# Order and depth of weight prefetch around the memory key/value product in phase 1

A Trainium2 kernel in Tile, reviewed for correctness before it was run.

## The reference

~~~python
import jax, jax.numpy as jnp
from jax import lax
import numpy as np
D_MODEL = 1024
BATCH = 1
SEQ = 2048
DEPTH = 1
GRID_W = 64
MEM_TOKENS = 256
MLSTM_HEADS = 4
MLSTM_QK_DIM = 64
MLSTM_V_DIM = 128
MLSTM_CHUNK = 64
MLSTM_CONV = 5
NA_HEADS = 8
NA_HEAD_DIM = 32
NA_WIN_ROWS = 8
NA_WIN_COLS = 16
MEM_HEADS = 4
MEM_HEAD_DIM = 64
N_BRANCH = 3
D_FF = 4 * D_MODEL
EPS = 1e-6
MLSTM_QK_W = MLSTM_HEADS * MLSTM_QK_DIM
MLSTM_V_W = MLSTM_HEADS * MLSTM_V_DIM
NA_W = NA_HEADS * NA_HEAD_DIM
MEM_W = MEM_HEADS * MEM_HEAD_DIM
IN_SPLITS = (2 * MLSTM_QK_W, MLSTM_V_W, MLSTM_V_W, 2 * MLSTM_HEADS, 2 * MLSTM_HEADS,
             3 * NA_W, MEM_W, N_BRANCH * D_MODEL)
D_IN = sum(IN_SPLITS)
kernel_name = 'hybrid_mlstm_natten_memxattn_block'
def rmsnorm(x, g):
    xf = x.astype(jnp.float32)
    y = xf * lax.rsqrt(jnp.mean(xf * xf, axis=-1, keepdims=True) + EPS)
    return (y * g.astype(jnp.float32)).astype(x.dtype)
def short_conv(x, w, b):
    c = x.shape[-1]
    y = lax.conv_general_dilated(
        x, w[:, None, :].astype(x.dtype), window_strides=(1,),
        padding=[(MLSTM_CONV // 2, MLSTM_CONV // 2)],
        dimension_numbers=('NWC', 'WIO', 'NWC'), feature_group_count=c)
    return y + b.astype(x.dtype)
def _mlstm_chunk_step(carry, inp):
    c_st, n_st, m_st = carry
    q, k, v, ig, lf = inp
    L = q.shape[-2]
    tril = jnp.tril(jnp.ones((L, L), dtype=bool))
    b = jnp.cumsum(lf, axis=-1)
    d_log = jnp.where(tril, b[..., :, None] - b[..., None, :] + ig[..., None, :], -jnp.inf)
    inter = b + m_st[..., None]
    m_t = jnp.maximum(inter, jnp.max(d_log, axis=-1))
    s = jnp.einsum('bhtd,bhsd->bhts', q, k) * jnp.exp(d_log - m_t[..., None])
    w_inter = jnp.exp(inter - m_t)
    num = (jnp.einsum('bhts,bhsv->bhtv', s, v)
           + w_inter[..., None] * jnp.einsum('bhvd,bhtd->bhtv', c_st, q))
    den = jnp.sum(s, axis=-1) + w_inter * jnp.einsum('bhd,bhtd->bht', n_st, q)
    h = num / jnp.maximum(jnp.abs(den), jnp.exp(-m_t))[..., None]
    b_last = b[..., -1]
    w_log = b_last[..., None] - b + ig
    m_new = jnp.maximum(b_last + m_st, jnp.max(w_log, axis=-1))
    decay = jnp.exp(b_last + m_st - m_new)
    ws = jnp.exp(w_log - m_new[..., None])
    c_new = decay[..., None, None] * c_st + jnp.einsum('bhs,bhsv,bhsd->bhvd', ws, v, k)
    n_new = decay[..., None] * n_st + jnp.einsum('bhs,bhsd->bhd', ws, k)
    return (c_new, n_new, m_new), h
def mlstm_chunkwise(q, k, v, ig, lf):
    bsz, s, nh, dk = q.shape
    dv = v.shape[-1]
    nc = s // MLSTM_CHUNK
    def chunks(a):
        a = a.reshape((bsz, nc, MLSTM_CHUNK, nh) + a.shape[3:])
        return jnp.swapaxes(jnp.moveaxis(a, 1, 0), 2, 3)
    init = (jnp.zeros((bsz, nh, dv, dk), jnp.float32),
            jnp.zeros((bsz, nh, dk), jnp.float32),
            jnp.full((bsz, nh), -jnp.inf, jnp.float32))
    _, hs = lax.scan(_mlstm_chunk_step, init,
                     (chunks(q), chunks(k), chunks(v), chunks(ig), chunks(lf)))
    return jnp.swapaxes(jnp.moveaxis(hs, 0, 1), 2, 3).reshape(bsz, s, nh, dv)
def neighbourhood_attention(q, k, v, rpb):
    bsz, s, nh, dh = q.shape
    rows = s // GRID_W
    win_r = min(NA_WIN_ROWS, rows)
    grid = lambda a: a.reshape(bsz, rows, GRID_W, nh, dh)
    qg, kg, vg = grid(q), grid(k), grid(v)
    row_start = jnp.clip(jnp.arange(rows) - win_r // 2, 0, rows - win_r)
    cols = jnp.arange(GRID_W)
    col_idx = (jnp.clip(cols - NA_WIN_COLS // 2, 0, GRID_W - NA_WIN_COLS)[:, None]
               + jnp.arange(NA_WIN_COLS))
    col_off = col_idx - cols[:, None] + (NA_WIN_COLS - 1)
    def one_row(r):
        rs = row_start[r]
        q_row = lax.dynamic_index_in_dim(qg, r, axis=1, keepdims=False)
        k_win = lax.dynamic_slice_in_dim(kg, rs, win_r, axis=1)[:, :, col_idx]
        v_win = lax.dynamic_slice_in_dim(vg, rs, win_r, axis=1)[:, :, col_idx]
        row_off = rs + jnp.arange(win_r) - r + (NA_WIN_ROWS - 1)
        bias = rpb[:, row_off[None, :, None], col_off[:, None, :]]
        sc = (jnp.einsum('bchd,bicjhd->bhcij', q_row, k_win).astype(jnp.float32)
              + bias.astype(jnp.float32)[None])
        p = jax.nn.softmax(sc.reshape(bsz, nh, GRID_W, win_r * NA_WIN_COLS), axis=-1)
        p = p.reshape(sc.shape).astype(v.dtype)
        return jnp.einsum('bhcij,bicjhd->bchd', p, v_win)
    out = lax.map(one_row, jnp.arange(rows))
    return jnp.moveaxis(out, 0, 1).reshape(bsz, s, nh * dh)
def memory_cross_attention(q, mem_n, w_mem_kv, g_mem_q, g_mem_k):
    bsz, s, _ = q.shape
    m = mem_n.shape[1]
    k, v = jnp.split(mem_n @ w_mem_kv, 2, axis=-1)
    q = rmsnorm(q.reshape(bsz, s, MEM_HEADS, MEM_HEAD_DIM), g_mem_q) * (MEM_HEAD_DIM ** -0.5)
    k = rmsnorm(k.reshape(bsz, m, MEM_HEADS, MEM_HEAD_DIM), g_mem_k)
    v = v.reshape(bsz, m, MEM_HEADS, MEM_HEAD_DIM)
    sc = jnp.einsum('bshd,bmhd->bhsm', q, k).astype(jnp.float32)
    p = jax.nn.softmax(sc, axis=-1).astype(v.dtype)
    return jnp.einsum('bhsm,bmhd->bshd', p, v).reshape(bsz, s, MEM_W)
def hybrid_layer(x, mem, g_mix, w_in, conv_w, conv_b, b_igate, b_fgate, g_mlstm, w_proj_mlstm,
                 g_na_q, g_na_k, rpb, w_proj_na, g_mem, w_mem_kv, g_mem_q, g_mem_k,
                 w_proj_mem, w_out, g_ffn, w_up, w_down):
    bsz, s, _ = x.shape
    h = rmsnorm(x, g_mix)
    z = h @ w_in
    split_idx = np.cumsum(np.array(IN_SPLITS))[:-1]
    qk_m, v_m, o_m, i_pre, f_pre, qkv_na, q_mem, gate_pre = jnp.split(z, split_idx, axis=-1)
    qk_m = jax.nn.silu(short_conv(qk_m, conv_w, conv_b))
    q_m, k_m = jnp.split(qk_m, 2, axis=-1)
    q_m = q_m.reshape(bsz, s, MLSTM_HEADS, MLSTM_QK_DIM).astype(jnp.float32) * (MLSTM_QK_DIM ** -0.5)
    k_m = k_m.reshape(bsz, s, MLSTM_HEADS, MLSTM_QK_DIM).astype(jnp.float32)
    vv = v_m.reshape(bsz, s, MLSTM_HEADS, MLSTM_V_DIM).astype(jnp.float32)
    i_log = i_pre.reshape(bsz, s, 2, MLSTM_HEADS).astype(jnp.float32) + b_igate.astype(jnp.float32)
    f_log = jax.nn.log_sigmoid(f_pre.reshape(bsz, s, 2, MLSTM_HEADS).astype(jnp.float32)
                               + b_fgate.astype(jnp.float32))
    flip = lambda a: jnp.flip(a, axis=1)
    h_fwd = mlstm_chunkwise(q_m, k_m, vv, i_log[:, :, 0], f_log[:, :, 0])
    h_bwd = flip(mlstm_chunkwise(flip(q_m), flip(k_m), flip(vv),
                                 flip(i_log[:, :, 1]), flip(f_log[:, :, 1])))
    h_m = rmsnorm(h_fwd + h_bwd, g_mlstm.reshape(MLSTM_HEADS, MLSTM_V_DIM))
    h_m = (h_m.reshape(bsz, s, MLSTM_V_W) * jax.nn.sigmoid(o_m.astype(jnp.float32))).astype(x.dtype)
    q_na, k_na, v_na = jnp.split(qkv_na.reshape(bsz, s, 3, NA_HEADS, NA_HEAD_DIM), 3, axis=2)
    q_na = rmsnorm(q_na[:, :, 0], g_na_q) * (NA_HEAD_DIM ** -0.5)
    k_na = rmsnorm(k_na[:, :, 0], g_na_k)
    h_na = neighbourhood_attention(q_na, k_na, v_na[:, :, 0], rpb)
    h_mem = memory_cross_attention(q_mem, rmsnorm(mem, g_mem), w_mem_kv, g_mem_q, g_mem_k)
    gates = jax.nn.sigmoid(gate_pre).reshape(bsz, s, N_BRANCH, D_MODEL)
    y = (gates[:, :, 0] * (h_m @ w_proj_mlstm)
         + gates[:, :, 1] * (h_na @ w_proj_na)
         + gates[:, :, 2] * (h_mem @ w_proj_mem))
    x = x + y @ w_out
    u = rmsnorm(x, g_ffn) @ w_up
    return x + jnp.square(jax.nn.relu(u)) @ w_down
def setup_inputs(seed: int = 0) -> dict:
    key = jax.random.key(seed)
    ks = jax.random.split(key, 24)
    nrm = lambda k, shape, scale: jax.random.normal(k, shape, jnp.float32) * scale
    gain = lambda k, shape: 1.0 + 0.1 * jax.random.normal(k, shape, jnp.float32)
    L = DEPTH
    f_bias = (jnp.linspace(3.0, 6.0, MLSTM_HEADS, dtype=jnp.float32)[None, None, :]
              + nrm(ks[8], (L, 2, MLSTM_HEADS), 0.1))
    return {
        'x': nrm(ks[0], (BATCH, SEQ, D_MODEL), 1.0),
        'mem': nrm(ks[1], (BATCH, MEM_TOKENS, D_MODEL), 1.0),
        'g_mix': gain(ks[2], (L, D_MODEL)),
        'w_in': nrm(ks[3], (L, D_MODEL, D_IN), D_MODEL ** -0.5),
        'conv_w': nrm(ks[4], (L, MLSTM_CONV, 2 * MLSTM_QK_W), MLSTM_CONV ** -0.5),
        'conv_b': nrm(ks[5], (L, 2 * MLSTM_QK_W), 0.02),
        'b_igate': nrm(ks[6], (L, 2, MLSTM_HEADS), 0.1),
        'b_fgate': f_bias,
        'g_mlstm': gain(ks[7], (L, MLSTM_V_W)),
        'w_proj_mlstm': nrm(ks[9], (L, MLSTM_V_W, D_MODEL), MLSTM_V_W ** -0.5),
        'g_na_q': gain(ks[10], (L, NA_HEAD_DIM)),
        'g_na_k': gain(ks[11], (L, NA_HEAD_DIM)),
        'rpb': nrm(ks[12], (L, NA_HEADS, 2 * NA_WIN_ROWS - 1, 2 * NA_WIN_COLS - 1), 0.1),
        'w_proj_na': nrm(ks[13], (L, NA_W, D_MODEL), NA_W ** -0.5),
        'g_mem': gain(ks[14], (L, D_MODEL)),
        'w_mem_kv': nrm(ks[15], (L, D_MODEL, 2 * MEM_W), D_MODEL ** -0.5),
        'g_mem_q': gain(ks[16], (L, MEM_HEAD_DIM)),
        'g_mem_k': gain(ks[17], (L, MEM_HEAD_DIM)),
        'w_proj_mem': nrm(ks[18], (L, MEM_W, D_MODEL), MEM_W ** -0.5),
        'w_out': nrm(ks[19], (L, D_MODEL, D_MODEL), D_MODEL ** -0.5),
        'g_ffn': gain(ks[20], (L, D_MODEL)),
        'w_up': nrm(ks[21], (L, D_MODEL, D_FF), D_MODEL ** -0.5),
        'w_down': nrm(ks[22], (L, D_FF, D_MODEL), D_FF ** -0.5),
    }
def reference(x, mem, g_mix, w_in, conv_w, conv_b, b_igate, b_fgate, g_mlstm, w_proj_mlstm,
              g_na_q, g_na_k, rpb, w_proj_na, g_mem, w_mem_kv, g_mem_q, g_mem_k,
              w_proj_mem, w_out, g_ffn, w_up, w_down):
    for l in range(DEPTH):
        x = hybrid_layer(x, mem, g_mix[l], w_in[l], conv_w[l], conv_b[l], b_igate[l], b_fgate[l],
                         g_mlstm[l], w_proj_mlstm[l], g_na_q[l], g_na_k[l], rpb[l], w_proj_na[l],
                         g_mem[l], w_mem_kv[l], g_mem_q[l], g_mem_k[l], w_proj_mem[l], w_out[l],
                         g_ffn[l], w_up[l], w_down[l])
    return x
_drawn_inputs = setup_inputs
def setup_inputs(seed=0):
    import zlib
    import numpy as np
    out = dict(_drawn_inputs(seed))
    spreads = {}
    factors = {'conv_b': 32.004,
     'b_igate': 64.0,
     'g_na_q': 6.629,
     'g_na_k': 6.582,
     'rpb': 28.737,
     'g_mem': 6.754,
     'g_mem_q': 8.0,
     'g_mem_k': 8.0,
     'g_mlstm': 7.255}
    for name, (base, spread) in spreads.items():
        noise = np.random.default_rng([zlib.crc32(name.encode()), seed]).standard_normal(out[name].shape)
        drawn = base * np.exp(spread * noise) if base else spread * noise
        out[name] = __import__('jax').numpy.asarray(drawn.astype(out[name].dtype))
    for name, factor in factors.items():
        out[name] = (out[name] * factor).astype(out[name].dtype)
    return out
~~~

## The kernel before

This version passed the check below.

Parts that the change does not touch are left out, as marked.

~~~python
import contextlib
import functools
import numpy as np
import concourse.bass as bass
from concourse import mybir
F32 = mybir.dt.float32
F32R = mybir.dt.float32r
BF16 = mybir.dt.bfloat16
AF = mybir.ActivationFunctionType
ALU = mybir.AluOpType
AX = mybir.AxisListType
PSUM = bass.MemoryType.PSUM
DRAM = bass.MemoryType.DRAM
D = 1024
S = 2048
TB = 512
LOW, LATER, LATER_A, SOON = 100, 60, 60, 40
START_2, ROWS_2 = 20, 8
ALONE = 6
CUT = 384
PAD = 256
EV = {1: 2, 2: 2, 3: 8}
XT = 2
PREP_V = 2
MEM_T, MEM_R = 6, 3
NA_LATER, NA_VALUES = 5, 3
NAB = 4
LATER_3 = 4
STORE = 'sync'
ORDER_0 = (2, 3, 0, 1)
WSP, WRAW, AHEAD = 5, 3, 5
NB = S // TB
SCRATCH = 1024
EPS = 1e-6
NEG = -1e30
FF = 4096
ROWS, GW = 32, 64
GATES_1, GATES_2 = [2, 3], [1, 0]
SPILL = [0, 1]
NA_RATE = {0: 1, 1: 1, 2: 1, 3: 2}
# ... lines 41 to 63 left out
class Body:
    def __init__(self, tc, a):
        self.tc, self.nc, self.a = tc, tc.nc, a
        self.n = 0
        self.later, self.ahead = LATER, AHEAD
        self.streams, self.qkq, self.memq, self.aux_end = [], [], [], False
        self.na_ready, self.na_end, self.na_rate, self.tk = [], False, 1, 0
        self.na_v, self.na_vfree, self.scored, self.na_keys = [], 2, False, {}
        self.jobs, self.out, self.split = [], (), ()
        self.wplan, self.wready = self.plan(), []
    def t(self, tag, shape, bufs, dt=F32):
        self.n += 1
        return self.p_a.tile(list(shape), dt, name=f"{tag}_{self.n}", tag=tag, bufs=bufs)
# ... lines 77 to 80 left out
    def ps(self, tag, shape=(128, 512)):
        self.n += 1
        return self.p_ps.tile(list(shape), F32, name=f"{tag}_{self.n}", tag=tag, padded_shape=[128, 512] if len(shape) == 2 else None)
    def tick(self):
        f = self.jobs.pop(0) if self.jobs else None
        if f:
            f()
        with self.queued(self.out):
            for g in list(self.streams):
                try:
                    next(g)
# ... lines 92 to 111 left out
    def plan(self):
        u = unit_index()
        self.down = u["down"]
        out = list(u["w_mem_kv"])
        for b in range(NB):
            for n in ("naqk", "qk", "navm", "v"):
# ... lines 118 to 124 left out
    def fetch(self, parts=1):
# ... lines 126 to 132 left out
        raw = self.p_w.tile([128, 1056], F32, name=f"wr_{self.n}", tag="wraw", bufs=WRAW)
        w = self.p_ws.tile([128, 2112], F32R, name=f"ws_{self.n}", tag="wsp", bufs=WSP)
        first = self.a["w_units"].shape[0]
        n = 1024 if i < first else 1056
        raw = raw[:, :n]
        w = w[:, :2 * n].rearrange("p (k l c) -> p l k c", k=nk, l=2)
        src = self.a["w_units"][i] if i < first else self.a["w_navm"][i - first]
        raw, src = (x.rearrange("p (k c) -> p k c", k=nk) for x in (raw, src))
        prio = self.tc.cur_priority
# ... lines 142 to 145 left out
        for k0 in range(0, nk, nk // parts):
            ks = slice(k0, k0 + nk // parts)
            s = nc.scalar.activation(w[:, 0, ks], raw[:, ks], AF.Copy)
            v = nc.vector.tensor_tensor(w[:, 1, ks], raw[:, ks], w[:, 0, ks].bitcast(F32), ALU.subtract)
        self.split = s.ins, v.ins
        self.tc.cur_priority -= self.later
        self.wready.append(w)
    def fetch_sums(self, i0, i1):
        nc = self.nc
        raw, ops = [], {}
        for i in (i0, i1):
            self.n += 1
            r = self.p_w.tile([128, 1056], F32, name=f"wr_{self.n}", tag="wraw", bufs=WRAW)[:, :1024]
# ... lines 159 to 161 left out
        for names in (("a11", "s2"), ("s1", "s3"), ("a12", "a22"), ("s4",)):
            self.n += 1
            w = self.p_ws.tile([128, 2112], F32R, name=f"ws_{self.n}", tag="wsp", bufs=WSP)
# ... lines 165 to 167 left out
        self.tc.cur_priority = prio + self.later
        def split(name, src):
            hi, lo = ops[name]
            nc.scalar.activation(hi, src, AF.Copy)
            nc.vector.tensor_tensor(lo, src, hi.bitcast(F32), ALU.subtract)
        split("a11", a11)
        split("a22", a22)
        split("a12", a12)
        nc.vector.tensor_tensor(a22, a21, a22, ALU.add)
        nc.vector.tensor_tensor(a21, a11, a21, ALU.subtract)
        nc.vector.tensor_tensor(a11, a22, a11, ALU.subtract)
        split("s2", a11)
        split("s1", a22)
        split("s3", a21)
        nc.vector.tensor_tensor(a12, a12, a11, ALU.subtract)
        split("s4", a12)
        self.tc.cur_priority -= self.later
        return {x: tuple(y.rearrange("p (k c) -> p k c", k=4) for y in ops[x]) for x in ops}
    def take(self, n=4):
        size = lambda: sum(4 if isinstance(w, dict) else 1 for w in self.wready)
        while (len(self.wready) < n or size() < n + self.ahead) and self.wplan:
            self.fetch()
        w, self.wready = self.wready[:n], self.wready[n:]
        return w
    def mm3(self, out, lhs, rhs, first, last, more=False):
        mm = self.nc.tensor.matmul
        if more:
            mm = functools.partial(mm, skip_group_check=True)
        mm(out, lhs[0], rhs[0], start=first, stop=False)
        mm(out, lhs[0], rhs[1], start=False, stop=False)
        mm(out, lhs[1], rhs[0], start=False, stop=last)
    def run(self):
        tc = self.tc
        with tc.tile_pool(name="ws", bufs=1) as self.p_ws, \
             tc.tile_pool(name="h", bufs=1) as self.p_h, \
             tc.tile_pool(name="w", bufs=1) as self.p_w, \
             tc.tile_pool(name="c", bufs=1) as self.p_c, \
             tc.tile_pool(name="dr", bufs=1, space=DRAM) as self.p_d:
# ... lines 206 to 208 left out
    def pad(self, pool, n):
        self.n += 1
        self.nc.vector.memset(pool.tile([128, n // 4], F32, name=f"pad_{self.n}"), 0.0)
    def psum(self, fn, **bufs):
        with self.tc.tile_pool(name="ps" + fn.__name__, bufs=1, space=PSUM) as pool:
            self.p_ps = PsPool(pool, bufs)
            fn()
    def phases(self):
# ... lines 217 to 219 left out
        with tc.tile_pool(name="x", bufs=1) as self.p_x, \
             tc.tile_pool(name="p1", bufs=1) as self.p_a:
            self.ev_bufs = EV[1]
            self.psum(self.phase_1, mm=2, tr=3, mx=3)
        with tc.tile_pool(name="b", bufs=1) as self.p_b:
            self.pad(self.p_b, PAD)
            with tc.tile_pool(name="p2", bufs=1) as self.p_a:
                self.ev_bufs = EV[2]
                self.psum(self.phase_2, mm=2, pn=2, mx=4)
            with tc.tile_pool(name="p3", bufs=1) as self.p_a:
                self.ev_bufs = EV[3]
                self.psum(self.phase_3, mm=8)
    def consts(self):
        nc, a = self.nc, self.a
        ct = lambda name, shape, dt=F32: self.p_c.tile(shape, dt, name=name)
# ... lines 235 to 243 left out
    def scratch(self):
        d = lambda name, shape, dt=F32: self.p_d.tile(shape, dt, name=name)
# ... lines 246 to 269 left out
    def rstd(self, ss, n, tag, factor=1.0):
# ... lines 271 to 273 left out
        r = self.sm_pool(tag).tile([128, k], F32, name=f"rs_{self.n}", tag="rs" + tag, bufs=4)
# ... lines 275 to 277 left out
    def small(self, k, tag):
        self.n += 1
        return self.sm_pool(tag).tile([128, k], F32, name=f"sm_{self.n}", tag=f"sm{tag}{k}", bufs=9 if k < 16 else 6)
    def sm_pool(self, tag):
        return self.p_a if tag == "l" else self.p_c
    def prep(self, xt, out, junk):
        nc = self.nc
        ss = self.small(1, "x")
        self.square = nc.scalar.activation(junk, xt, AF.Square, accum_out=ss).ins,
        r = self.rstd(ss, D, "x")
        nc.vector.tensor_scalar(out, xt, r, None, ALU.mult)
    def trans_part(self, xh, dst, t, g):
        nc = self.nc
# ... lines 291 to 293 left out
        for j in range(4):
# ... lines 295 to 298 left out
            v = nc.vector.scalar_tensor_tensor(lo, p[:, j], gain, hi.bitcast(F32), ALU.mult, ALU.subtract)
        self.turned = s.ins, v.ins
    def trans(self, xh, dst, t, later=0):
        jobs = [lambda g=g: self.trans_part(xh[:, g * 512:g * 512 + 512], dst, t, g) for g in range(2)]
        if later:
            self.jobs += [None] * (later - len(self.jobs) - 1) + jobs
        else:
            for f in jobs:
                f()
    def load_norm(self, src, xt=None):
        if xt is None:
            xt = self.x_tile(src)
        else:
            self.nc.sync.dma_start(xt, src)
        self.prep(xt, xt, self.t("ev", [128, D], EV[1], BF16))
        return xt
    def phase_1(self):
        nc, a = self.nc, self.a
        p_a = self.p_a
        nc.scalar.activation(p_a.tile([128, 16], F32, name="warm"), self.mhalf, AF.Exp)
        self.xorder = [(0, t) for t in ORDER_0] + [(b, t) for b in range(1, NB) for t in range(4)]
        self.xhs = []
        self.hT = self.p_h.tile([128, 2, 8, TB], F32R, name="hT", tag="hT", bufs=1)
        self.streams = [self.unit_stream(self.qkq, [(1, 3)]), self.unit_stream(self.memq, [(3,), (3,)]), self.na_stream()]
        self.mem_setup()
        self.bif = p_a.tile([16, 1], F32, name="bif")
        nc.sync.dma_start(self.bif, a["b_if"])
        cw = p_a.tile([128, 4, 6], F32, name="cw")
        nc.sync.dma_start(cw, a["conv_wb"])
        self.cw = p_a.tile([128, 4, 6], F32, name="cws")
        nc.vector.tensor_scalar(self.cw[:, 0:2], cw[:, 0:2], 1.0 / 16, None, ALU.mult)
        nc.vector.tensor_scalar(self.cw[:, 2:4], cw[:, 2:4], 0.5, None, ALU.mult)
        self.nsb = [p_a.tile([128, 480], F32, name=f"nsb{i}") for i in range(3)]
        for x in self.nsb:
            nc.vector.memset(x, 0.0)
        self.halo = p_a.tile([128, 4, 4], F32, name="halo")
        nc.vector.memset(self.halo, 0.0)
        gna = p_a.tile([128, 2], F32, name="gna_raw")
        nc.sync.dma_start(gna, a["g_na"])
        self.gna = p_a.tile([128, 2], F32, name="gna")
# ... lines 339 to 344 left out
        self.drain()
    def prep_x(self, xt=None):
        if self.xorder:
            nc = self.nc
            b, t = self.xorder.pop(0)
            r0 = b * TB + t * 128
            if b == 0:
                self.xhs.append((self.load_norm(self.a["x"][r0:r0 + 128], xt), t, False))
                return
            xt = self.x_tile(self.a["xT"][4 * b + t]).rearrange("p (k t) -> p k t", k=8)
            rb = self.rb[:, t * 128:(t + 1) * 128]
            for k in range(8):
                nc.vector.scalar_tensor_tensor(xt[:, k], xt[:, k], self.gmix[:, k:k + 1], rb, ALU.mult, ALU.mult)
            self.xhs.append((xt, t, True))
    def trans_x(self, later=1):
        if self.xhs:
            xh, t, major = self.xhs.pop(0)
            if not major:
                self.trans(xh, self.hT, t, later)
                return
            self.jobs += [None] * (later - len(self.jobs) - 1)
            for g in range(2):
                self.jobs.append(lambda g=g: self.split_part(xh[:, 4 * g:4 * g + 4], self.hT, t, g))
    def split_part(self, p, dst, t, g):
        nc = self.nc
# ... lines 370 to 373 left out
    def rms_x(self, b):
        nc = self.nc
        ss = self.small(4, "x")
        load = lambda t: self.x_tile(self.a["x"][b * TB + t * 128:b * TB + t * 128 + 128])
        xs = [load(0)]
        yield
        xs.append(load(1))
        for t in range(4):
            yield
            xt = xs[t]
            nc.scalar.activation(xt, xt, AF.Square, accum_out=ss[:, t:t + 1])
            if t < 2:
                xs.append(load(t + 2))
        yield
        r = self.rstd(ss, D, "x")
# ... lines 389 to 398 left out
    def x_tile(self, src):
        self.n += 1
        xt = self.p_x.tile([128, D], F32, name=f"xt_{self.n}", tag="xt", bufs=XT)
        self.nc.sync.dma_start(xt, src)
        return xt
    def lhs_tok(self, hT, k, t):
        sl = slice(t * 128, (t + 1) * 128)
# ... lines 406 to 422 left out
    def block_a(self, b):
# ... lines 424 to 435 left out
        if b + 1 < NB:
            rms = self.rms_x(b + 1)
            self.jobs += [lambda: next(rms, None), None] * 8 + [lambda: next(rms, None)] * 5
        if b in SPILL:
            for k in range(8):
                self.jobs += [lambda k=k: self.store(self.scr["hT"][b][:, :, k], hT[:, :, k].bitcast(F32)), None]
        for c in range(4):
            self.conv(b, c, self.ch_group(self.take(1)[0], hT))
# ... lines 444 to 458 left out
        for g in {0: [0], 1: [1, 2], 2: [3, 4], 3: [5, 6, 7]}[b]:
            self.na_ready.append(g)
        self.jobs += [None, None, lambda: self.if_rows(b, zif)]
        w, sums = self.take(4), None
        for t in range(4):
            if t == PREP_V and b + 1 < NB and b not in GATES_1:
                self.prep_x()
            p = self.tok_group(hT, w, t)
            s = self.ev()
# ... lines 468 to 472 left out
        if b in GATES_1:
            sums, qs = None, list(range(7)) if b + 1 < NB else list(range(7, 15))
            for j in range(24):
                if j == 22 and b + 1 < NB:
                    self.prep_x()
                self.gate(b, j)
                if j < 21 or b + 1 == NB:
# ... lines 480 to 485 left out
        for t in range(4):
            if t:
                self.trans_x()
            if t < 3:
                self.prep_x()
            p = self.tok_group(hT, w, t)
            s = self.ev()
# ... lines 493 to 536 left out
    def phase_2(self):
        nc, a = self.nc, self.a
        hB = self.p_b.tile([128, 2, 8, TB], F32R, name="hB", tag="B", bufs=1)
        load = lambda k: nc.sync.dma_start(hB[:, :, k].bitcast(F32), self.scr["hT"][GATES_2[1]][:, :, k])
        self.jobs += [None] * 4
        for k in range(8):
            self.jobs += [lambda k=k: load(k), None]
        self.h2 = [self.hT, hB]
        self.ml_consts()
# ... lines 546 to 552 left out
        self.gq += [(1, j, True, whole) for j in range(ALONE)]
        self.late_gates(lambda: self.streams)
        self.drain()
    def ml_stream(self):
# ... lines 557 to 561 left out
        slot = 0
        dirs = [list(range(16)), list(range(15, -1, -1))]
        live = [[], []]
        when = {0: [3, 2], 1: [1], 2: [], 3: [3, 1, 2, 1, 2, 3, 1, 0]}
# ... lines 566 to 582 left out
    def conv(self, b, c, p):
        nc = self.nc
        last = b == NB - 1
        n = TB + 2 if last else TB
        self.n += 1
        z = self.p_a.tile([128, TB + 6], F32, name=f"cz_{self.n}", tag="cz", bufs=3)
        nc.vector.tensor_copy(z[:, 0:4], self.halo[:, c])
        self.out = nc.scalar.activation(z[:, 4:4 + TB], p, AF.Copy).ins,
        if last:
            nc.vector.memset(z[:, 4 + TB:], 0.0)
        else:
# ... lines 594 to 596 left out
        y = self.p_a.tile([128, TB + 2], F32, name=f"cy_{self.n}", tag="cy", bufs=2)[:, :n]
# ... lines 598 to 600 left out
        th = self.p_a.tile([128, TB + 2], F32, name=f"ct_{self.n}", tag="cy", bufs=2)[:, :n]
# ... lines 602 to 607 left out
    def ml_consts(self):
        nc, p = self.nc, self.p_a
        t = lambda name, shape, dt=F32: p.tile(shape, dt, name=name)
# ... lines 611 to 619 left out
        self.state = [None, None]
        self.marks = ()
    def row(self, tag, shape, bufs=2):
        self.n += 1
        return self.p_a.tile(list(shape), F32, name=f"{tag}_{self.n}", tag=tag, bufs=bufs)
# ... lines 625 to 627 left out
    def ml_logsig(self):
        nc = self.nc
        view = lambda ap: ap.rearrange("r (s t) -> (r s) t", t=128)
        f, e, u, l = self.quarters()
        nc.sync.dma_start(f, view(self.scr["fg"]))
# ... lines 633 to 642 left out
    def ml_rows(self, n):
# ... lines 644 to 646 left out
        dirs = [(d, n if d == 0 else 3 - n, slice(32 * d, 32 * d + 4)) for d in range(2)]
        rev = lambda d, x: x[:, ::-1] if d else x
        for d, b, hs in dirs:
            for x, name in ((lf, "lf"), (ig, "ig")):
# ... lines 651 to 686 left out
    @contextlib.contextmanager
    def queued(self, marks):
        with contextlib.ExitStack() as stack:
            for ins in marks:
                stack.enter_context(self.tc.issue_after(ins))
            yield
    def behind(self):
        return self.queued(self.marks)
    def ml_chunk(self, d, c):
        nc = self.nc
        b, cc = c // 4, c % 4
        cs = slice(cc * 128, cc * 128 + 128)
        first = c == (0 if d == 0 else 15)
        final = c == (15 if d == 0 else 0)
        tl = 127 if d == 0 else 0
        R = self.rows[d, b]
        second = c >= 8 if d == 0 else c < 8
        given = second and (d, c) != (0, 8)
        gives = not second and (d, c) != (1, 8)
        sk = self.t(f"sk{d}", [128, 6, 128], 1) if given or gives else None
        if given:
# ... lines 708 to 715 left out
        nc.sync.dma_start(rb, self.scr["r"][d][b][cc].unsqueeze(0).to_broadcast([128, 4, 128]))
        if not first:
            wb = self.row(f"wb{d}", (128, 2, 128), bufs=3)
            for i in range(2):
# ... lines 720 to 730 left out
        elif gives or not final:
            pk = self.ps("mx")[:, 0:256].rearrange("p (a b) -> p a b", b=128)
            for j in range(2):
                nc.tensor.transpose(pk[:, j], qk[:, 2 + j], self.ident)
        if not first:
            qw = self.row(f"qw{d}", (128, 2, 128), bufs=2)
            nc.gpsimd.tensor_tensor(qw, qk[:, 0:2], wb, ALU.mult)
        yield
        pt = self.t(f"pt{d}", [128, 4, 128], 1)
        par = lambda x, i: x.rearrange("p (a b) t -> p a b t", b=2)[:, :, i]
        if not given:
            psc = [self.ps("mx", (128, 2, 128)) for _ in range(2)]
# ... lines 743 to 762 left out
        yield
        if second:
            hf = self.t(f"hf{d}", [128, 4, 128], 1)
            nc.sync.dma_start(hf, self.scr["hf"][c].rearrange("t (h e) -> t h e", h=4))
        yield
        C = self.state[d]
        pn = [self.ps("pn", (128, 2, 129)) for _ in range(2)]
        mm = functools.partial(nc.tensor.matmul, skip_group_check=True)
        for h in range(4):
            mm(pn[h % 2][:, h // 2], pt[:, h], v1[:, h], start=h < 2, stop=first)
        for h in range(4) if not first else ():
            hp = slice((h % 2) * 64, (h % 2) * 64 + 64)
            mm(pn[h % 2][:, h // 2], qw[hp, h // 2], C[hp, h // 2], start=False, stop=True)
        yield
        if not final:
# ... lines 778 to 782 left out
            for j in range(2):
                if first:
                    nc.vector.tensor_copy(Cn[:, j], pu[:, j])
                else:
# ... lines 787 to 789 left out
        den = self.small(4, "l")
        marks = []
        for j in range(2):
            marks.append(nc.scalar.activation(den[:, j::2], pn[j][:, :, 128], AF.Abs))
        nc.vector.tensor_tensor(den, den, R["em"][:, cc], ALU.max)
        rec = self.small(4, "l")
        nc.vector.reciprocal(rec, den)
        h = self.t(f"h{d}", [128, 4, 128], 1)
        for j in range(2):
            marks.append(nc.vector.tensor_tensor(par(h, j), pn[j][:, :, 0:128],
                                                 rec[:, j::2].unsqueeze(2).to_broadcast([128, 2, 128]), ALU.mult))
        self.marks = marks[1].ins, marks[3].ins
        if not second:
            self.store(self.scr["hf"][c], h.rearrange("p a b -> p (a b)"))
            return
# ... lines 805 to 827 left out
    def na_qk(self, b, t, z):
# ... lines 829 to 854 left out
        if t % 2 == 1:
            fl = lambda x: x.rearrange("p a b c d -> p (a b c d)")
            self.store(fl(self.scr["qs"][:, 2 * b + t // 2]), fl(self.stq).bitcast(F32))
        stk = self.t("stk", [128, 2, 2, 128], 1, F32R)
# ... lines 859 to 864 left out
    def na_stream(self):
        todo, fetched, prev, ready = [], [], [], []
        biases, freed = [], [0] * NAB
        cur = last = None
        late = False
        while True:
# ... lines 871 to 876 left out
            if todo and not fetched and (cur is None or cur["h"] > 0):
                last = self.na_unit(*todo.pop(0), last, 4 if cur else 8)
                fetched.append(last)
                biases += [(last, h) for h in range(4)]
            if cur is None and not fetched and self.na_end and not prev and not ready:
                return
# ... lines 883 to 918 left out
    def na_load_qk(self, g, hg):
# ... lines 920 to 922 left out
        q = self.p_a.tile([96, 4, 256], F32R, name=f"naq{g}_{hg}", tag="naq", bufs=2)
        k = self.p_a.tile([96, 4, 11 * 64], F32R, name=f"nak{g}_{hg}", tag="nak", bufs=2)
# ... lines 925 to 942 left out
    def na_load_v(self):
# ... lines 944 to 950 left out
        vt = self.p_a.tile([120, 4, 128], F32, name=f"nav{g}_{hg}_{half}", tag="nav", bufs=2)
# ... lines 952 to 956 left out
    def na_bias(self, u, h):
        bias = self.p_a.tile([128, 440], F32, name=f"nab{u['g']}_{u['hg']}_{u['half']}_{h}", tag="nab", bufs=NAB)
# ... lines 959 to 976 left out
        nc.vector.tensor_scalar(sb[:, :nk], sb[:, :nk], rs, None, ALU.mult)
        kp = len(u["kts"]) * 120
        if u["g"] == 7:
            nc.vector.memset(sb[:, nk:kp], 0.0)
        return u, h, sb
    def na_transpose(self, u, h, sb):
        nc = self.nc
        nkt = len(u["kts"])
        ptp = self.ps("tr", (128, 4, 128))
        for j in range(nkt):
            nc.tensor.transpose(ptp[0:120, j], sb[:, j * 120:(j + 1) * 120], self.ident)
        pt = self.t("npt", [120, 4, 128], 5)
        if h % 2 == 0:
            nc.scalar.activation(pt[:, :nkt], ptp[0:120, :nkt], AF.Copy)
        else:
            nc.vector.tensor_copy(pt[:, :nkt], ptp[0:120, :nkt])
        u["pts"].append(pt)
    def na_values(self, u):
        nc = self.nc
        g, hg, half, ho, kts, pts = (u[x] for x in ("g", "hg", "half", "ho", "kts", "pts"))
        po = self.ps("mx")[:, 0:128]
        for j, (r0, n) in enumerate(kts):
            for h in range(4):
                nc.tensor.matmul(po[h * 32:(h + 1) * 32], u["vt"][:n * 40, j, h * 32:(h + 1) * 32], pts[h][:n * 40, j],
                                 start=j == 0, stop=j == len(kts) - 1, tile_position=(0, h * 32))
        self.na_vfree += 1
        self.na_load_v()
        hv = ho.rearrange("p l (r c) -> p l r c", c=64)[:, :, :, half * 32:half * 32 + 32]
        pv = po.rearrange("p (r c) -> p r c", c=32)
        nc.scalar.activation(hv[:, 0], pv, AF.Copy)
        nc.vector.tensor_tensor(hv[:, 1], pv, hv[:, 0].bitcast(F32), ALU.subtract)
        if half == 1:
            self.store(self.scr["hna"][:, :, hg, g * 256:(g + 1) * 256], ho.bitcast(F32))
    def mem_setup(self):
        nc, a, p_a = self.nc, self.a, self.p_a
        warm = self.ps("mx")
        for _ in range(9):
            nc.tensor.matmul(warm[:, 0:128], self.ones, self.ones, start=True, stop=True)
        gm = p_a.tile([128, 8], F32, name="gmem")
        self.gmix = p_a.tile([128, 8], F32, name="gmix")
        nc.scalar.dma_start(gm, a["g_mem"])
        mT = p_a.tile([128, 4 * 704], F32, name="memT", tag="nak", bufs=2)[:, :2 * D].rearrange("p (k t) -> p k t", k=8)
        later, self.later = self.later, 0
        for k in range(0, 8, 2):
            if k == 0:
                self.fetch(2)
            (nc.sync if k else nc.scalar).dma_start(mT[:, k:k + 2], a["memT"][k * 128:(k + 2) * 128].rearrange("(k p) t -> p k t", p=128))
            for i in (k, k + 1):
                hi, lo, g = self.hT[:, 0, i, 0:256], self.hT[:, 1, i, 0:256], gm[:, i:i + 1]
                nc.scalar.activation(hi, mT[:, i], AF.Copy, scale=g)
                nc.vector.scalar_tensor_tensor(lo, mT[:, i], g, hi.bitcast(F32), ALU.mult, ALU.subtract)
            if k:
                self.fetch()
            if k == 2:
                nc.sync.dma_start(self.gmix, a["gT_mix"])
                self.prep_x()
        self.prep_x()
        self.later = 0
        with self.queued(self.square):
            self.fetch()
        first = self.split
        self.later = 120
        with self.queued(first):
            self.fetch()
        second = self.split
        w = self.take(4)
        self.later = later
        xs = p_a.tile([128, 4 * 704], F32, name="xstage", tag="nak", bufs=2)
        gq = p_a.tile([128, 2], F32, name="gmqk_raw")
        nc.sync.dma_start(gq, a["g_mem_qk"])
        self.gmqk = p_a.tile([128, 2], F32, name="gmqk")
        nc.vector.tensor_scalar(self.gmqk[:, 0:1], gq[:, 0:1], 0.125, None, ALU.mult)
        nc.vector.tensor_copy(self.gmqk[:, 1:2], gq[:, 1:2])
        self.mk = p_a.tile([128, 2, 2, 256], F32R, name="mk")
        self.mv = p_a.tile([128, 2, 256], F32, name="mv")
        ps = [self.ps("mx") for _ in range(2)]
        self.trans_x(MEM_T)
        turns, marks = self.jobs[-2:], first + second
        def turn(f, marks):
            with self.queued(marks()):
                f()
        self.jobs[-2:] = [lambda f=f: turn(f, lambda: marks) for f in turns]
        self.jobs += [lambda i=i: turn(lambda: self.prep_x(xt=xs[:, i * D:(i + 1) * D]), lambda: self.turned + second) for i in range(2)]
        for k in range(8):
            wk = w[k // 2]
            for t in range(2):
                self.mm3(ps[t], self.lhs_tok(self.hT, k, t), (wk[:, 0, k % 2], wk[:, 1, k % 2]), k == 0, k == 7)
            self.tick()
        self.memz = []
        for t, p in enumerate(ps):
            z = self.t("zm", [128, 256], 4)
            with self.queued(self.turned):
                nc.scalar.activation(z, p[:, 0:256], AF.Copy)
                nc.vector.tensor_copy(self.mv[:, t], p[:, 256:512])
            self.memz.append(z)
    def mem_rms(self):
        nc, a, p_a = self.nc, self.a, self.p_a
        mt = p_a.tile([128, 4 * 704], F32, name="mtok", tag="nak", bufs=2)[:, :2 * D].rearrange("p (t c) -> p t c", t=2)
        nc.sync.dma_start(mt, a["mem"].rearrange("(t p) c -> p t c", p=128))
        ss = self.small(2, "x")
        for t in range(2):
            nc.scalar.activation(mt[:, t], mt[:, t], AF.Square, accum_out=ss[:, t:t + 1])
        rm = self.rstd(ss, D, "m")
        self.memq += [self.mem_keys(t, z, rm[:, t:t + 1]) for t, z in enumerate(self.memz)]
    def mem_keys(self, t, z, rm):
        nc = self.nc
        nc.vector.tensor_scalar(z, z, rm, None, ALU.mult)
        nc.vector.tensor_scalar(self.mv[:, t], self.mv[:, t], rm, None, ALU.mult)
        yield from self.mem_norm(z)
        yield
        yield
        self.mem_trans(z, self.mk[:, :, :, t * 128:(t + 1) * 128], self.gmqk[:, 1:2])
    def mem_norm(self, z):
        nc = self.nc
        z4 = z.rearrange("p (h e) -> p h e", h=4)
        sq = self.t("sq", [128, 16, 32], 1).rearrange("p (h x) e -> p h (x e)", h=4)[:, :, 0:64]
        nc.scalar.activation(sq, z4, AF.Square)
        ss = self.small(4, "m")
        nc.vector.tensor_reduce(ss, sq, AX.X, ALU.add)
        r = self.rstd(ss, 64, "m")
        yield
        nc.gpsimd.tensor_tensor(z4, z4, r.unsqueeze(2).to_broadcast([128, 4, 64]), ALU.mult)
    def mem_trans(self, z, dst, g):
        nc = self.nc
        pt = self.ps("tr", (128, 4, 128))[:, 0:2]
        for p in range(2):
            nc.tensor.transpose(pt[:, p], z[:, p * 128:(p + 1) * 128], self.ident)
        nc.scalar.activation(dst[:, 0], pt, AF.Copy, scale=g)
        nc.vector.scalar_tensor_tensor(dst[:, 1], pt, g, dst[:, 0].bitcast(F32), ALU.mult, ALU.subtract)
    def mem_unit(self, b, t, z):
        nc = self.nc
        yield from self.mem_norm(z)
        yield
        q = self.t("mq", [128, 2, 2, 128], 2, F32R)
        self.mem_trans(z, q, self.gmqk[:, 0:1])
        yield
        es = []
        self.scored = True
        psc = [self.ps("mx", (128, 2, 256)) for _ in range(2)]
        for p in range(2):
            for i, (lq, lk) in enumerate(((0, 0), (0, 1), (1, 0))):
                for j in range(2):
                    js = slice(j * 64, j * 64 + 64)
                    nc.tensor.matmul(psc[j][:, p], q[js, lq, p], self.mk[js, lk, p], start=i == 0, stop=i == 2)
        nms, sms = ([self.small(2, "m") for _ in range(2)] for _ in range(2))
        for nm, pj in zip(nms, psc):
            nc.vector.tensor_reduce(nm, pj, AX.X, ALU.max, negate=True)
        for nm, sm, pj in zip(nms, sms, psc):
# ... lines 1125 to 1156 left out
    def phase_3(self):
        nc, a = self.nc, self.a
        X = self.p_a.tile([128, 5, 2, 4, TB], F32R, name="X")
        self.X = {x: X[:, i] for i, x in enumerate(("b11", "t2", "t1", "t3", "b22"))}
        planes = lambda x: self.X[x].rearrange("p l k t -> p (l k) t")
        mix = [[planes("b11"), planes("t2")], [planes("t3"), planes("b22")]]
        self.gffn = self.p_a.tile([128, 8], F32, name="gffn")
        order = list(reversed(range(NB)))
        for j in range(2):
            self.load_mix(order[j], mix[j])
        nc.sync.dma_start(self.gffn, a["gT_ffn"])
        self.late_gates(lambda: True)
        B = self.p_b.tile([128, 2, 2, 4, TB], F32R, name="B", tag="B", bufs=1)
        self.X.update(b21=B[:, 0], t4=B[:, 1])
        for i in range(0, NB, 2):
            pair = order[i:i + 2]
            if i:
                self.hT = self.p_h.tile([128, 2, 8, TB], F32R, name="yT", tag="hT", bufs=1)
            yT = [[planes("b21"), planes("t4")], [self.hT[:, l] for l in range(2)]]
            self.ahead = 4
            self.merge(pair, mix, yT)
            self.out_proj(pair, yT)
            self.up_tiles(i)
            for q in range(FF // 256):
                if q == 2:
                    self.means()
                self.mlp_up(i // 2, q)
            self.ahead = AHEAD
            self.mlp_down(i // 2, pair, [(b, m) for b, m in zip(order[i + 2:i + 4], mix)])
    def load_mix(self, b, mix):
# ... lines 1187 to 1250 left out
    def operands(self, x, half, j, k, kept):
        nc, X = self.nc, self.X
        g = self.gffn[:, 4 * half + k:4 * half + k + 1]
        part = lambda n, l: X[n][:, l, k]
        f32 = lambda n, l: part(n, l).bitcast(F32)
        stt = nc.vector.scalar_tensor_tensor
        def split(n, src, scale=None):
            if scale is None:
                nc.scalar.activation(part(n, 0), src, AF.Copy)
# ... lines 1260 to 1273 left out
        elif half == 0:
            split("b11", x, g)
            e = self.ev()
            nc.vector.tensor_tensor(e, kept.pop(k), x, ALU.subtract)
            split("t1", e, g)
        elif j == 0:
            t2 = less(x, "t1", g)
            split("b22", x, g)
            split("t2", t2)
            split("t3", less(t2, "b11"))
        else:
            split("b21", x, g)
            split("t4", less(x, "t2", g))
    def up_tiles(self, i):
        u = self.p_h.tile([128, 8192], F32, name=f"u{i}", tag="hT", bufs=1)
# ... lines 1289 to 1291 left out
    def mlp_up(self, i, q):
        nc = self.nc
        w, = self.take(1)
        c11, p6, c12, c21 = (self.ps("mm") for _ in range(4))
        def product(p, l, r, first):
            lhs, rhs = w[l], self.X[r]
            for k in range(4):
                self.mm3(p, (lhs[0][:, k], lhs[1][:, k]), (rhs[:, 0, k], rhs[:, 1, k]), first and k == 0, k == 3, not first)
                if k % 2:
                    self.tick()
        add = lambda o, x, y: nc.vector.tensor_tensor(o, x, y, ALU.add)
        o = self.uout[q % 2]
        p1, p5, u2, u3 = self.utmp
# ... lines 1305 to 1332 left out
    def mlp_down(self, i, pair, then):
        nc = self.nc
        S, T, B = (lambda n: ("s", n)), (lambda h, n: ("t", h, n)), (lambda h, n: ("b", h, n))
# ... lines 1336 to 1338 left out
        acc = self.p_h.tile([128, 4, 4, 512], F32, name=f"acc{i}", tag="hT", bufs=1)
# ... lines 1340 to 1342 left out
        if then:
            rings += [(38, 4, ("t3", "b22", "b21", "t4", "t1")), (49, 2, ("b21", "t4", "t1"))]
        ring = lambda n: [r for r in rings if r[0] <= n][-1]
        def fetch():
            n = total - len(todo)
# ... lines 1348 to 1355 left out
            else:
                self.n += 1
                raws[1] = self.p_w.tile([128, 1056], F32, name=f"wr_{self.n}", tag="wraw", bufs=WRAW)[:, :1024].rearrange("p (u c) -> p u c", u=2)
# ... lines 1359 to 1370 left out
        for q in range(0, FF // 256, 4):
            for _, _, s, more, out in products:
                last = q == FF // 256 - 4 and (out, s, more) in ((0, 1, False), (3, 0, True), (1, 1, True), (2, 0, True))
                j, h0 = pair[out // 2], out % 2 * 512
                r2 = self.gbc[:, out // 2 * TB:(out // 2 + 1) * TB]
                first = [] if out in seen else [self.ev() for _ in range(4)]
                for t, x in enumerate(first):
                    nc.sync.dma_start(x, self.scr["x2"][j][out % 2 * 4 + t])
                    nc.vector.tensor_tensor(x, x, r2, ALU.mult)
                def evict(t, p):
                    c = acc[:, out, t]
                    nc.vector.tensor_tensor(c, first[t] if first else c, p, ALU.add)
                    if last:
                        x = self.ev()
                        nc.vector.tensor_tensor(x, c, r2, ALU.mult)
                        self.store(self.a["out"][h0 + t * 128:h0 + t * 128 + 128, j * TB:(j + 1) * TB], x)
                def product(t, p, at, dq):
                    d, ts = dq % 2, slice(t * 128, t * 128 + 128)
                    self.mm3(p, (at[:, 0, 2 + d, ts], at[:, 1, 2 + d, ts]), (at[:, 0, d], at[:, 1, d]),
                             not more and dq == 0, dq == 3, more)
                if last and out == 2 and not then:
                    for t, p in enumerate(sets[s]):
                        for dq in range(4):
# ... lines 1394 to 1396 left out
                for dq in range(4):
                    if dq % 2 == 0:
                        while todo and len(ready) < ring(total - len(todo))[1]:
                            fetch()
                        if then and used in (39, 51):
                            self.load_mix(*then[used == 51])
# ... lines 1403 to 1414 left out
class PsPool:
    def __init__(self, pool, bufs):
        self.pool, self.bufs = pool, bufs
    def tile(self, shape, dt, name, tag, padded_shape=None):
# ... lines 1419 to 1421 left out
        t = self.pool.tile([128, 512], dt, name=name, tag=tag, bufs=self.bufs[tag])
# ... lines 1423 to 1443 left out
def layout(inp):
    g = {k: (v[0] if k not in ("x", "mem") else v[0]) for k, v in inp.items()}
    bc = lambda v: np.ascontiguousarray(np.broadcast_to(v.reshape(1, -1), (128, v.size)))
    w = g["w_in"]
    bif = np.concatenate([g["b_igate"].reshape(8, 1), g["b_fgate"].reshape(8, 1)])
# ... lines 1449 to 1452 left out
    return dict(
# ... lines 1454 to 1457 left out
        g_na=np.stack([np.tile(g["g_na_q"], 4), np.tile(g["g_na_k"], 4)], axis=1),
        g_mem_qk=np.stack([np.tile(g["g_mem_q"], 2), np.tile(g["g_mem_k"], 2)], axis=1),
        rpb=_rpb_layout(g["rpb"]))
def kernel(**inputs):
# ... lines 1462 to 1466 left out
    for k, v in layout({k: np.asarray(v) for k, v in inputs.items()}).items():
        v = np.ascontiguousarray(v)
        arrays[f"in_{k}_dram"] = v
        a[k] = nc.dram_tensor(f"in_{k}_dram", v.shape, mybir.dt.from_np(v.dtype), kind="ExternalInput").ap()
    a["out"] = nc.dram_tensor("out_0_dram", (D, S), F32, kind="ExternalOutput").ap()
# ... lines 1472 to 1476 left out
~~~

## The change

The memory set-up used to trace three further weight fetches just before its matmuls, and their splitting work could land on the scalar and vector engines ahead of the first x tile's transposes. The change lowers the read-ahead for that one `take(4)`. It then traces one fetch from inside the job queue, placed behind the second half of the x transpose. The two remaining x preparations are queued behind that fetch, so the scalar and vector engines do the transpose evacuation, the weight split and the normalisation in that order.

~~~diff
--- before.py
+++ after.py
@@ -1038,9 +1038,11 @@
         self.later = 120
         with self.queued(first):
             self.fetch()
         second = self.split
+        self.ahead = 3
         w = self.take(4)
+        self.ahead = AHEAD
         self.later = later
         xs = p_a.tile([128, 4 * 704], F32, name="xstage", tag="nak", bufs=2)
         gq = p_a.tile([128, 2], F32, name="gmqk_raw")
         nc.sync.dma_start(gq, a["g_mem_qk"])
@@ -1050,14 +1052,20 @@
         self.mk = p_a.tile([128, 2, 2, 256], F32R, name="mk")
         self.mv = p_a.tile([128, 2, 256], F32, name="mv")
         ps = [self.ps("mx") for _ in range(2)]
         self.trans_x(MEM_T)
-        turns, marks = self.jobs[-2:], first + second
+        turns, marks = self.jobs[-2:], list(first + second)
         def turn(f, marks):
             with self.queued(marks()):
                 f()
         self.jobs[-2:] = [lambda f=f: turn(f, lambda: marks) for f in turns]
-        self.jobs += [lambda i=i: turn(lambda: self.prep_x(xt=xs[:, i * D:(i + 1) * D]), lambda: self.turned + second) for i in range(2)]
+        preps = [lambda i=i: self.prep_x(xt=xs[:, i * D:(i + 1) * D]) for i in range(2)]
+        def last():
+            turn(turns[1], lambda: marks)
+            turn(self.fetch, lambda: self.turned)
+            marks.extend(self.turned + self.split)
+        self.jobs[-1:] = [last]
+        self.jobs += [lambda f=f: turn(f, lambda: marks) for f in preps]
         for k in range(8):
             wk = w[k // 2]
             for t in range(2):
                 self.mm3(ps[t], self.lhs_tok(self.hT, k, t), (wk[:, 0, k % 2], wk[:, 1, k % 2]), k == 0, k == 7)
~~~

## The check

The check is the build for the chip, then a run in the instruction-level simulator with its race detector on. The run must end, and the outputs must be finite and agree with the reference within bounds. The ways it can end:

A. it passes
B. a data race: two accesses to the same memory (SBUF, PSUM or DRAM) that nothing orders, a PSUM bank conflict among them
C. a semaphore race: a wait that different increments can meet, or an increment or clear that is not ordered with a wait and can change what the wait sees
D. deadlock or hang: instructions wait on each other for ever, whether the build finds the cycle, the simulator stops, or the run times out
E. NaN or inf turns up in an output or on the way
F. wrong values: finite, but they differ from the reference by more than the check allows
G. a read of memory that was never written or still holds another tile's data, or an access out of bounds
H. the build refuses the kernel: no space, an operand or instruction that the hardware rules do not allow, or a check of the builder such as low-precision accumulation
I. the chip stops the program with an error

## The review, before the run

The arithmetic is unchanged. What moves is when weight units are fetched and which scalar and vector instructions carry ordering edges. The risks are therefore a cycle between slots and edges, a wrong unit in `wready`, and Python scoping.

**Fetch counts.** The k loop traces four fetches, and the `queued(self.square)` and `queued(first)` blocks bring it to six.
- Before: `size() < 4 + 5` gave nine fetches, with five left after the take.
- After: `4 + 3` gives seven, with three left. The job appends the eighth, so four are left.
- `self.ahead = AHEAD` is restored at once, so the next `take(n)` fills to n + 5 as before and merely fetches one more.
- `wplan` is popped in order and `wready` appended in order, so every consumer gets the same unit. Safe.

**Job timing.** `trans_x(MEM_T)` on an empty list gives five `None` and two turns. With the preps there are nine entries, as before. Ticks follow k = 0..7, so turn 0 runs after k = 5, `last` after k = 6, prep 0 after k = 7, and prep 1 at the next tick outside. Unit 8 is in `wready` before any later `take`.

**Slots of `wsp` (5).** Tiles 1–5 fill them. Tile 6 needs `w[0]` (k = 0, 1), tile 7 needs `w[1]` (k = 2, 3), and tile 8 needs `w[2]` (k = 4, 5). All those matmuls are traced before `last`, and none depends on the x transposes or preps. Safe.

**Slots of `wraw` (3).** Raw 8 reuses the slot released by split 5. Split 5 sits behind the Square of the second x tile, which is traced earlier. Safe.

**Ordering cycle; this place deserves the least trust.** The PSUM page of the Trainium skill says the scalar and vector queues are strict FIFO, so an edge against a dependency would hang.
- The chain is split 5, split 6, turns 0 and 1, split 8, preps 0 and 1.
- Split 6 needs matmuls k = 0, 1. The turns need the already prepared x tile and `tr` banks. Split 8 needs matmuls k = 4, 5 and its load.
- No arrow returns from a prep to any of these. For their operands, matmuls k = 6, 7 need only `w[3]`, the split memory in `hT` and two `mx` banks.
- The `z` copies are behind `self.turned` only; either order against split 8 is acyclic.
- Split 7 is unqueued and precedes split 8 by tag order. For its slot it needs only `w[1]`.

**`ev` (2) and `nak` (2).** The prep junk tiles and `xs` keep their places in tag order. `xs` is the second `nak` tile, beside `mT`. Delaying the preps holds nothing that split 8 needs.

**`hT`.** The first transposed tile is t = 2 (`ORDER_0`), columns 256–383. The memory operands use 0–255, so there is no overlap. Data dependencies stay tracked; the new edges only add order.

**Python.** `marks` is now a list and is extended, not rebound. The preps read it after `last` has run. `self.turned` and `self.split` are tuples, so their sum extends properly. `lambda: self.turned` is evaluated after `turns[1]`, so it names the right pair. `turn`'s parameter hides `marks` only locally, and `turns` still holds the raw lambdas.

**Priority.** The job's fetch runs with `self.later` restored to 60, since `self.later = later` precedes the loop. The same value is subtracted at the end, so the priority counter stays balanced.

**Space, banks, numerics.** No tile shape, tag or buffer count changes. PSUM use and start/stop flags are the same, as are the hi/lo splits. No new read of unwritten memory appears: unit 8 is written by its load and both split halves before its first matmul.

The residue is hidden lines in `fetch` and a rescheduled order exposing something latent.

A 0.90, B 0.01, C 0.01, D 0.05, E 0.003, F 0.01, G 0.007, H 0.008, I 0.002.

Forecast: A

## The result

The version passed the check. It also gave the right result on a Trainium2 chip.

## An earlier try

An earlier version of this change deadlocked:

~~~text
DeadlockException: Deadlock detected!
Tile cz_92_921 (needed by I-922, InstTensorCopy from kernel.py::589) is waiting for a slot of tag 'cz' of pool 'p1' (bufs=3); all of that tag's slots are held by cz_72_741, cz_77_792, cz_87_871.
Tile ws_29_434 (needed by I-436, InstActivation from kernel.py::148) is waiting for a slot of tag 'wsp' of pool 'ws' (bufs=5); all of that tag's slots are held by ws_15_291, ws_16_296, ws_17_301, ws_22_384, ws_28_429.
Tile wr_32_448 (needed by I-450, InstDMACopy from kernel.py::145) is waiting for a slot of tag 'wraw' of pool 'w' (bufs=3); all of that tag's slots are held by wr_29_433, wr_30_438, wr_31_443.
Tile nab0_0_1_0_1518 (needed by I-1519, InstDMACopy from kernel.py::960) is waiting for a slot of tag 'nab' of pool 'p1' (bufs=4); all of that tag's slots are held by nab0_0_0_0_1302, nab0_0_0_1_1311, nab0_0_0_2_1319, nab0_0_0_3_1366.
Tile xt_203_1662 (needed by I-1663, InstDMACopy from kernel.py::402) is waiting for a slot of tag 'xt' of pool 'x' (bufs=2); all of that tag's slots are held by xt_164_1440, xt_187_1579.
If the tiles on a line above must be live at the same time, raise bufs= for their tag or give some of them another tag.
[cut]
~~~

From that version to this one:

~~~diff
--- before.py
+++ after.py
@@ -1047,26 +1047,30 @@
         gq = p_a.tile([128, 2], F32, name="gmqk_raw")
         nc.sync.dma_start(gq, a["g_mem_qk"])
         self.gmqk = p_a.tile([128, 2], F32, name="gmqk")
         nc.vector.tensor_scalar(self.gmqk[:, 0:1], gq[:, 0:1], 0.125, None, ALU.mult)
         nc.vector.tensor_copy(self.gmqk[:, 1:2], gq[:, 1:2])
         self.mk = p_a.tile([128, 2, 2, 256], F32R, name="mk")
         self.mv = p_a.tile([128, 2, 256], F32, name="mv")
         ps = [self.ps("mx") for _ in range(2)]
         self.trans_x(MEM_T)
-        turns, marks = self.jobs[-2:], first + second
+        turns, marks = self.jobs[-2:], list(first + second)
         def turn(f, marks):
             with self.queued(marks()):
                 f()
         self.jobs[-2:] = [lambda f=f: turn(f, lambda: marks) for f in turns]
         preps = [lambda i=i: self.prep_x(xt=xs[:, i * D:(i + 1) * D]) for i in range(2)]
-        self.jobs[-1:] = [lambda: (turn(turns[1], lambda: marks), turn(self.fetch, lambda: self.turned))]
-        self.jobs += [lambda f=f: turn(f, lambda: self.turned + self.split) for f in preps]
+        def last():
+            turn(turns[1], lambda: marks)
+            turn(self.fetch, lambda: self.turned)
+            marks.extend(self.turned + self.split)
+        self.jobs[-1:] = [last]
+        self.jobs += [lambda f=f: turn(f, lambda: marks) for f in preps]
         for k in range(8):
             wk = w[k // 2]
             for t in range(2):
                 self.mm3(ps[t], self.lhs_tok(self.hT, k, t), (wk[:, 0, k % 2], wk[:, 1, k % 2]), k == 0, k == 7)
             self.tick()
         self.memz = []
         for t, p in enumerate(ps):
             z = self.t("zm", [128, 256], 4)
             with self.queued(self.turned):
~~~

## Which parts matter

Each of these was run through the same check:

- the change without its part at lines 1042 to 1043 (from `w = self.take(4)`) of the kernel before: deadlocked ("DeadlockException: Deadlock detected! / Tile cz_92_921 (needed by I-922, InstTensorCopy from kernel.py::589) is waiting for a slot of tag 'cz' of pool 'p1' (bufs=3); all of that tag's slots are held by cz_72_741, cz_77_792, cz_87_871. / Tile ws_24_394 (needed by I-396, InstActivation from kernel.py::148) is waiting for a slot of tag 'wsp' of pool 'ws' (bufs=5); all of that tag's slots are held by ws_15_291, ws_16_296, ws_17_301, ws_18_306, ws_19_311.")
- the change without its part at lines 1059 to 1059 (from `self.jobs += [lambda i=i: turn(lambda: self.prep_x(xt=xs[:, i * D:(i +`) of the kernel before: passed the check

## Why

The values cannot change. The fetch order, the matmuls and the hi/lo splits are the same. The risk was a cycle between slots and ordering edges, and three runs bear on it.

**The slot count behind `self.ahead = 3`.** Six units are fetched before `w = self.take(4)`: four in the loop, one under `queued(self.square)`, one under `queued(first)`. With ahead 3 the take stops at seven and leaves units 5, 6 and 7. The job then fetches unit 8. `wsp` has five slots (`WSP` is 5), so unit 8 takes over from unit 3, whose matmuls are k = 4 and 5. Those are traced before `last` runs and need none of the queued x work.

With the old ahead of 5 the take brings the count to nine units and leaves 5 to 9. The job's fetch is then unit 10, and its slot comes from unit 5. In code order unit 5 is fetched first, unit 10 is split inside the job, and unit 5's readers come after the eight matmul steps of this function. Both remaining preps stand behind unit 10's split. Unit 5's readers are in left-out code; presumably they use the hidden state that those preps feed.

The run without the two `ahead` lines shows this state. `ws_24_394` waits, and the slots are held by `ws_15_291` to `ws_19_311`, five units in a row. On that reading the split waits for a slot, the slot for unit 5's readers, the readers for the preps, and the preps for the split.

**Which split the preps stand behind.** Here `marks` is a list. `last` extends it once with `self.turned + self.split`, straight after its own fetch, and both preps read that list. Later fetches cannot move it.

The earlier try already had ahead 3, since its diff touches nothing above the `gq` line. Its preps read `self.turned + self.split` when each job ran. Prep 0 runs in the k = 7 tick, directly after the tick with the fetch. Prep 1 runs at the next tick outside, by when further fetches could be traced.

The deadlock report fits. With three units left, `ws_15` to `ws_17` are units 5 to 7 and `ws_22_384` is unit 8. `ws_28_429` and `ws_29_434` follow. The numbers of `wr_29_433`, `wr_30_438`, `wr_31_443` and `wr_32_448` step evenly, so these fetches were traced back to back. Unit 5 is traced first, `ws_29_434` later, and `ws_29_434` needs unit 5's slot. If prep 1 stood behind the split of `ws_29_434` or of a fetch after it, it waited on a slot that only work needing prep 1 could free.

The passing version gives each prep four more marks, `first + second`. More edges cannot remove a cycle, so the late reading is what the fix removed.

**Lowering `ahead` alone.** The run that kept the old prep line has no job fetch, since `preps` and `last` are absent. It passed. So the lower read-ahead breaks nothing alone, and it is needed only because of the job's fetch.

**Slips not run.** Extending `marks` before `turn(self.fetch, ...)` would have named the split before unit 8's and lost the intended order. Leaving `self.ahead` at 3 for the following takes would have changed later read-ahead.

**Not settled.** The code between the end of this function and the next `tick` is partly left out, so the exact take before prep 1 is inferred from tile numbers. The `cz`, `nab` and `xt` lines look like work stuck further on, but the earlier try's report is cut. No run shows whether the new order is faster.

## On a chip

This version also gave the right result on a Trainium2 chip, so the values there are not in doubt for that run. Neither the simulator pass nor that result gives a time, and nothing shown says whether the reordered scalar and vector work is quicker.

## The review in hindsight

The forecast was right. The deciding step was the slot count: "Tile 6 needs `w[0]` (k = 0, 1), tile 7 needs `w[1]` (k = 2, 3), and tile 8 needs `w[2]` (k = 4, 5)". It shows that the job's fetch draws its slot from a unit whose matmuls are already traced. The run without the lower `ahead` confirms that this count decides: two units more, and the slot belongs to unit 5.

The review also saw that "`marks` is now a list and is extended, not rebound" and placed prep 1 "at the next tick outside". Put together, those two remarks explain why a fixed list is needed where a late read of `self.split` is not safe.

There are two real gaps. The review treated the list as a scoping question under "Python" and did not say that reading `self.split` in prep 1's job could be a deadlock. It also did not say that `self.ahead = 3` is a requirement of the job's fetch. Both margins were there to be counted in the code: five slots, and a job that outlives the function.

## What to carry to other kernels

When a fetch is moved into a deferred job and other work is queued behind it, count which older tile's slot it takes, and check that this tile's last reader does not depend on the queued work. A read-ahead setting can be part of that proof. When a deferred job names instructions to wait for, fix the names when they are made: an attribute that later code overwrites can point the edge at an instruction that itself needs the job.
